# A change to a kernel

A Trainium2 kernel in Tile. Each change is traced through the code before it is run; then its result is given, and at the end why.

## The inputs

From the reference program:

~~~python
D_MODEL = 1024
BATCH = 1
SEQ = 256
DEPTH = 2
GRID_W = 64
CTX_LEN = 256
CHUNK = 128
Q_BLOCK = 128
EPS = 1e-6
ROPE_BASE = 10000.0
ML_HEADS = 4
ML_DQK = D_MODEL // (2 * ML_HEADS)
ML_DV = D_MODEL // (2 * ML_HEADS)
RET_HEADS = 4
RET_DQK = D_MODEL // (2 * RET_HEADS)
RET_DV = D_MODEL // (2 * RET_HEADS)
DA_HEADS = 8
DA_DHEAD = D_MODEL // (2 * DA_HEADS)
DA_DV = 2 * DA_DHEAD
N_GROUPS = 4
EXPERTS_PER_GROUP = 8
N_EXPERTS = N_GROUPS * EXPERTS_PER_GROUP
TOP_K = 2
D_EXPERT = D_MODEL // 2
MOE_BLOCK = 256
N_EVEN = (DEPTH + 1) // 2
N_ODD = DEPTH // 2
EVEN_SPLITS = (ML_HEADS * ML_DQK, ML_HEADS * ML_DQK, ML_HEADS * ML_DV, ML_HEADS * ML_DV,
               2 * ML_HEADS, 2 * ML_HEADS,
               RET_HEADS * RET_DQK, RET_HEADS * RET_DQK, RET_HEADS * RET_DV, RET_HEADS * RET_DV)
EVEN_IN = sum(EVEN_SPLITS)
EVEN_SPLIT_IDX = tuple(int(s) for s in np.cumsum(EVEN_SPLITS)[:-1])
EVEN_MIX_W = ML_HEADS * ML_DV + RET_HEADS * RET_DV
F32 = jnp.float32
~~~

The reference program's inputs, by name, type and shape:

~~~text
x: float32 [1, 256, 1024]
c: float32 [1, 1024]
ctx: float32 [1, 256, 1024]
c_ctx: float32 [1024]
w_mod: float32 [2, 1024, 6144]
b_mod: float32 [2, 6144]
norm1_g: float32 [2, 1024]
norm2_g: float32 [2, 1024]
w_in_even: float32 [1, 1024, 4112]
ml_gate_b: float32 [1, 2, 2, 4]
ml_norm_g: float32 [1, 4, 128]
ret_log_decay: float32 [1, 2, 4]
ret_norm_g: float32 [1, 4, 128]
w_out_even: float32 [1, 1024, 1024]
w_in_odd: float32 [1, 1024, 3072]
da_lambda: float32 [1, 4, 64]
da_norm_g: float32 [1, 8, 128]
w_out_odd: float32 [1, 1024, 1024]
router_g_w: float32 [2, 1024, 4]
router_g_b: float32 [2, 4]
router_e_w: float32 [2, 1024, 32]
router_e_b: float32 [2, 32]
w1: float32 [2, 32, 1024, 512]
w3: float32 [2, 32, 1024, 512]
w2: float32 [2, 32, 512, 1024]
final_norm_g: float32 [1024]
~~~

## The kernel

This version passes the check below. Parts that the changes do not touch are left out, as marked.

~~~python
import itertools
import math
from contextlib import ExitStack
import numpy as np
import concourse.bass as bass
import concourse.tile as tile
from concourse import mybir
from concourse._compat import with_exitstack
F32 = mybir.dt.float32
F32R = mybir.dt.float32r
BF16 = mybir.dt.bfloat16
I32 = mybir.dt.int32
# ... lines 13 to 19 left out
CAP = 64
NEXP = 32
LAM_INIT = 0.8 - 0.6 * math.exp(-0.3)
def _tables():
# ... lines 24 to 28 left out
    cols["iota"] = np.broadcast_to(np.arange(1, CAP + 1, dtype=f), (128, CAP))
# ... lines 30 to 55 left out
    off, at = {}, 0
# ... lines 57 to 63 left out
def tile_backbone(ctx, tc, x, c, ctx_in, c_ctx, w_mod, b_mod, norm1_g, norm2_g, w_in_even, ml_gate_b,
# ... lines 65 to 72 left out
        if DBG is not None and name in DBG:
            nc.sync.dma_start(DBG[name], ap)
    def open_pool(name, bufs=1, side="left", space=None):
# ... lines 76 to 79 left out
    slots, once = [0, 0, 0], []
    keep = open_pool("keep")
# ... lines 82 to 261 left out
        for half in range(2):
# ... lines 263 to 287 left out
        for half in range(2):
# ... lines 289 to 350 left out
        nt = t1 - t0
# ... lines 352 to 372 left out
    class Router:
# ... lines 374 to 405 left out
        def part(self, i0, tiles, banks, m2, rows, pool, pp, lgp, vh, vl, acc):
            m, q = len(tiles), 1 if tiles[0] < 2 else 0
            last = i0 + m == self.nt
# ... lines 409 to 419 left out
            if last:
# ... lines 421 to 426 left out
            for half in range(2):
                hs = slice(512 * half, 512 * half + 512)
                for i, j in enumerate(tiles):
# ... lines 430 to 433 left out
                    end = last and half and i == m - 1
# ... lines 435 to 462 left out
                    v = self.v[:, i] if last else pool.tile([128, 8, 128], F32, tag="vk", bufs=1, name="vk")
# ... lines 464 to 469 left out
                    if not last:
                        self.low(i0 + i, v)
            def filler(src):
                if last:
# ... lines 474 to 510 left out
        def finish(self, rk, idle):
            nt, selb, eg, e = self.nt, self.selb, self.eg, self.e
            for i in range(nt):
                for q in range(i):
                    mm(rk[:, i, :], lhsT=ones_b.to_broadcast([128, 128]), rhs=selb[:, q, :], start=(q == 0), stop=False)
                mm(rk[:, i, :], lhsT=stri_b, rhs=selb[:, i, :], start=(i == 0), stop=True)
            for i in range(nt):
                mm(rk[:, nt, :], lhsT=ones_b.to_broadcast([128, 128]), rhs=selb[:, i, :], start=(i == 0), stop=(i == nt - 1))
            gst, post, got = gs[:, 0:nt], pos[:, 0:nt], go[:, 0:nt]
            V.scalar_tensor_tensor(post, rk[:, 0:nt, :], 1.0, selb[:, 0:nt], op0=ALU.add, op1=ALU.mult)
            for i in range(nt):
                busy(idle, pos[:, i, :], 208)
            def st(name):
                return keep.tile([128, nt], F32, tag=f"r_{name}", name=name)
            def gates():
                V.tensor_scalar(ovf, rk[:, nt, :], CAP + 0.5, None, op0=ALU.is_ge)
                g1, g2 = st("g1"), st("g2")
                V.tensor_reduce(g1, eg, axis=AX.X, op=ALU.add)
                V.scalar_tensor_tensor(g1, e, 1.0, g1, op0=ALU.add, op1=ALU.mult)
                V.reciprocal(g1, g1)
                V.tensor_tensor(g2, e, g1, op=ALU.mult)
                V.tensor_tensor(gst, gst, g1.unsqueeze(2).to_broadcast([128, nt, 32]), op=ALU.mult)
                for i in range(nt):
                    V.scalar_tensor_tensor(gst[:, i], self.sec[:, i], g2[:, i:i + 1], gst[:, i], op0=ALU.mult, op1=ALU.add)
                V.scalar_tensor_tensor(got, post, CAP + 0.5, gst, op0=ALU.is_ge, op1=ALU.mult)
            self.gates = gates
    def row(vec, q, hl, pool, pp, name):
        r = pool.tile([128, D], F32, tag=name, name=name)
        for half, ps in bcast_row(vec, q, hl, pp, "ps"):
            S.activation(r[:, 512 * half:512 * half + 512], ps, AF.Copy)
        return r
    def moe(l, tiles, rt, ahead):
        nt = len(tiles)
        nT = 128 * nt
        nq = 2 if nt == 4 else 1
        vh, vl = rt.vh, rt.vl
        pool = open_pool(f"moe{l}")
        pp = open_pool(f"moeps{l}", space=PSUM)
        w1v = w1[l].rearrange("e (p k) f -> e p k f", k=8)
        w3v = w3[l].rearrange("e (p k) f -> e p k f", k=8)
        w2v = w2[l].rearrange("e (p k) d -> e p k d", k=4)
        sel, xgs, NTMP = {}, {}, 3
        mpool = [open_pool(f"moea{l}")]
        def space(tag, pool=pool):
            return pool.tile([128, 2048], F32R, tag=tag, name="w0")
        at = state["slot"] % len(slots)
        slots[:] = slots[at:] + slots[:at]
        state["slot"] = 0
        slots.append(lambda: space("ws"))
        once[:] = slots
        del once[[n for n, at in enumerate(once) if at == 0][-1]]
        once.insert(7, lambda: space("xg1"))
        extra = [lambda: space("m", mpool[0]), lambda: space("yhl")]
        once.insert(9, extra.pop(l))
        once.insert(11, extra.pop())
        def prep(eg):
            es = slice(4 * eg, 4 * eg + 4)
            sel[eg] = pool.tile([128, nt, 4, CAP], F32R, tag="Pm", bufs=1, name="Pm")
            xgs[eg] = pool.tile([128, 8, 4 * CAP], F32, tag=f"xg{eg % 2}", bufs=1, name="xg")
            return V.tensor_tensor(sel[eg], iota.unsqueeze(1).unsqueeze(1).to_broadcast([128, nt, 4, CAP]),
                                   pos[:, 0:nt, es].unsqueeze(3).to_broadcast([128, nt, 4, CAP]), op=ALU.is_equal)
        def bank(shape, name):
            return pp.tile(shape, F32, tag="x", bufs=4, name=name)
        def gather(eg, kk):
            Pm, xg = sel[eg], xgs[eg]
            pg = bank([128, 2, 4 * CAP], "ga")
            for r in range(2):
                k = 2 * kk + r
                for i in range(nt):
                    rhs = Pm[:, i].rearrange("p e s -> p (e s)")
                    if eg == 0 and i >= nt - 2:
                        mm(pg[:, r, :], lhsT=rt.v[:, i - nt + 2, k, :], rhs=rhs.bitcast(F32), start=(i == 0), stop=(i == nt - 1))
                        continue
                    mm(pg[:, r, :], lhsT=vh[i][:, k, :], rhs=rhs, start=(i == 0), stop=False)
                    mm(pg[:, r, :], lhsT=vl[i][:, k, :], rhs=rhs, start=False, stop=(i == nt - 1))
            S.activation(xg[:, 2 * kk:2 * kk + 2, :], pg, AF.Copy)
        def gated(p):
            Pg = pool.tile([128, nt, 2, CAP], F32, tag="Pg", name="Pg")
            for i in range(nt):
                for q in range(2):
# ... lines 591 to 601 stand in the diff
            return Gm, gsl
        def scatter(Gm, yhl, half, final=False):
            yh, yl = yhl[:, 0, half], yhl[:, 1, half]
            hs = slice(512 * half, 512 * half + 512)
            for i, j in enumerate(tiles):
                sc = bank([128, 512], "sc")
                mm(sc, lhsT=Gm[:, i, :], rhs=yh, start=True, stop=False)
                mm(sc, lhsT=Gm[:, i, :], rhs=yl, start=False, stop=True)
                if nq == 1:
                    V.tensor_tensor(h[j][:, hs], sc, h[j][:, hs], op=ALU.add)
                    yield
                    continue
                tmp = mpool[0].tile([128, 512], F32, tag="tmp", bufs=NTMP, name="tmp")
                V.tensor_tensor(tmp, sc, m5s[0][:, 1 if j < 2 else 0, hs], op=ALU.mult)
                (V if final and half else G).tensor_tensor(h[j][:, hs], h[j][:, hs], tmp, op=ALU.add)
                if final:
                    square(half, j)
                yield
        def square(half, j):
            junk = pool.tile([128, 512], F32, tag="g", bufs=1, name="junk")
            S.activation(junk, h[j][:, 512 * half:512 * half + 512], AF.Square, accum_out=ssq[:, half, j:j + 1])
        m5s = []
        def start():
            mpool.pop().release()
            mpool.append(open_pool(f"moeb{l}"))
            hl = split_rows(mpool[0], msb2, ("tmp", "tmp"), NTMP)
            m5 = mpool[0].tile([128, nq, D], F32, name="m5")
            m5s.append(m5)
            for q in range(nq):
                for half in range(2):
                    ps = bank([128, 512], "bcps")
                    mm(ps, lhsT=sel2[:, 2 + half, q:q + 1].to_broadcast([128, 128]), rhs=hl, start=True, stop=True)
                    S.activation(m5[:, q, 512 * half:512 * half + 512], ps, AF.Copy)
        srcs = []
        late = 2 if nq == 1 else 0
        for e in range(0, NEXP + late, 2):
            if e < NEXP:
                for q in range(2):
                    for half in range(2):
                        srcs += [(w[e + q, :, 4 * half:4 * half + 4, :], (4, 512)) for w in (w1v, w3v)]
            if late <= e < NEXP:
                for kk in range(2):
                    srcs += [(w2v[e + q - late, :, 2 * kk:2 * kk + 2, :], (2, 1024)) for q in range(2)]
        for half in range(late):
            for kk in range(2):
                srcs.append((w2v[NEXP - 2:NEXP, :, 2 * kk:2 * kk + 2, 512 * half:512 * half + 512].rearrange("e p k d -> p e k d"),
                             (2, 2, 512)))
        loaded = []
        def fetch(n):
            for _ in range(min(n, len(srcs))):
                loaded.append(wslot(*srcs.pop(0)))
        def take():
            if not loaded:
                fetch(1)
            return loaded.pop(0)
        def count_overflow():
            novf = pool.tile([128, 1], F32, tag="novf", bufs=1, name="novf")
            V.tensor_reduce(novf, ovf, axis=AX.X, op=ALU.add)
            novi = pool.tile([128, 1], I32, tag="novi", bufs=1, name="novi")
            V.tensor_copy(novi, novf)
            return nc.values_load(novi[0:1, 0:1], min_val=0, max_val=nT * 2 // (CAP + 1))
        def overflow(n_ov):
            ob = pool.tile([128, nt, 128], F32, tag="Pm", bufs=1, name="ob")[:, :, 0:32]
            km = pool.tile([128, 1], F32, tag="okm", bufs=1, name="okm")
            oh = pool.tile([128, 32], F32, tag="Pg", name="ooh")
            eid = pool.tile([128, 1], I32, tag="oid", bufs=1, name="oid")
            gcol = pool.tile([128, nt], F32, tag="ogc", bufs=1, name="ogc")
            def oslot(src):
                v = mpool[0].tile([128, 512], F32, tag="tmp", bufs=NTMP, name="ow")
                nc.sync.dma_start(v, src)
                return v
            with tc.For_i(0, n_ov, 1):
                V.tensor_tensor(oh, ovf, cost, op=ALU.mult)
                V.tensor_reduce(km, oh, axis=AX.X, op=ALU.max)
                V.tensor_scalar(oh, oh, km, None, op0=ALU.is_equal)
                V.tensor_tensor(ovf, ovf, oh, op=ALU.subtract)
                V.tensor_scalar(km, km, -1.0, float(NEXP), op0=ALU.mult, op1=ALU.add)
                V.tensor_copy(eid, km)
                V.tensor_tensor(ob, go[:, 0:nt, :], oh.unsqueeze(1).to_broadcast([128, nt, 32]), op=ALU.mult)
                V.tensor_reduce(gcol, ob, axis=AX.X, op=ALU.add)
                ev = nc.values_load(eid[0:1, 0:1], engines=(mybir.EngineType.SP,), min_val=0, max_val=NEXP - 1)
                for i, j in enumerate(tiles):
# ... lines 684 to 690 left out
                            T.transpose(pt[:, kk, :], vs[:, 4 * half + kk, :], ident)
                        S.activation(xt[:, 4 * half:4 * half + 4, :], pt, AF.Copy)
                    pa = pp.tile([128, 512], F32, tag="f1", bufs=2, name="opa")
                    pb = pp.tile([128, 512], F32, tag="f1", bufs=2, name="opb")
                    for k in range(8):
                        for wv, ps in ((w1v, pa), (w3v, pb)):
                            w = oslot(wv[bass.ds(ev, 1), :, k, :].squeeze(0))
                            mm(ps, lhsT=xt[:, k, :], rhs=w, start=(k == 0), stop=(k == 7))
                    gg = mpool[0].tile([128, 512], F32, tag="tmp", bufs=NTMP, name="og")
                    S.activation(gg, pa, AF.Silu)
                    V.tensor_tensor(gg, gg, pb, op=ALU.mult)
                    gps = bank([128, 4, 128], "ogt")
                    gv = gg.rearrange("s (p k) -> s k p", k=4)
                    for k in range(4):
                        T.transpose(gps[:, k, :], gv[:, k, :], ident)
                    gT = pool.tile([128, 8, 256], F32, tag="xg1", name="ogT").rearrange("p a b -> p (a b)")[:, 0:512].rearrange("p (a b) -> p a b", a=4)
                    S.activation(gT, gps, AF.Copy)
                    y = [pp.tile([128, 512], F32, tag="y", bufs=2, name="oy") for _ in range(2)]
                    for k in range(4):
                        for half in range(2):
                            w = oslot(w2v[bass.ds(ev, 1), :, k, 512 * half:512 * half + 512].squeeze(0))
                            mm(y[half], lhsT=gT[:, k, :], rhs=w, start=(k == 0), stop=(k == 3))
                    for half in range(2):
                        hs = slice(512 * half, 512 * half + 512)
                        tmp = mpool[0].tile([128, 512], F32, tag="tmp", bufs=NTMP, name="otmp")
                        V.scalar_tensor_tensor(tmp, y[half], gcol[:, i:i + 1], m5s[0][:, cq, hs], op0=ALU.mult, op1=ALU.mult)
                        V.tensor_tensor(h[j][:, hs], h[j][:, hs], tmp, op=ALU.add)
        def pe_order():
            order = tc.manual_schedule(engines={mybir.EngineType.PE})
            order.__enter__()
            return order
        def up(p, q, gg):
            xg = xgs[p // 2]
            o1, o3 = (64, 0) if q == 0 else (0, 64)
            f1 = pp.tile([128, 512], F32, tag="f1", bufs=2, name="f1")
            xsl = slice((2 * (p % 2) + q) * CAP, (2 * (p % 2) + q + 1) * CAP)
            for half in range(2):
                if p == 0 and q == 0 and half:
                    for kk in (2, 3):
                        gather(0, kk)
                    with tc.issue_after(chosen.ins):
                        for i in range(nt - 2, nt):
                            rt.low(i, rt.v[:, i - nt + 2])
                wa, wb = take(), take()
                for kk in range(4):
                    k = 4 * half + kk
                    mm(f1[o1:o1 + 64, :], lhsT=xg[:, k, xsl], rhs=wa[:, kk, :], start=(k == 0), stop=(k == 7),
                       tile_position=(0, o1))
                    mm(f1[o3:o3 + 64, :], lhsT=xg[:, k, xsl], rhs=wb[:, kk, :], start=(k == 0), stop=(k == 7),
                       tile_position=(0, o3))
            S.activation(gg[o3:o3 + 64, :], f1[o1:o1 + 64, :], AF.Silu)
            V.tensor_tensor(gg[o3:o3 + 64, :], gg[o3:o3 + 64, :], f1[o3:o3 + 64, :], op=ALU.mult)
        def turn_hidden(gg, tag):
            gps = bank([128, 4, 128], "gt")
            gv = gg.rearrange("s (p k) -> s k p", k=4)
            for k in range(4):
                T.transpose(gps[:, k, :], gv[:, k, :], ident)
            if tag == "g":
                gT = pool.tile([128, 512], F32, tag="g", name="gT")
            else:
                gT = pool.tile([128, 2048], F32R, tag=tag, name="gT").bitcast(F32)[:, 0:512]
            gT = gT.rearrange("p (a b) -> p a b", a=4)
            S.activation(gT, gps, AF.Copy)
            return gT
        def y_banks():
            return [pp.tile([128, 512], F32, tag="y", bufs=2, name="y") for _ in range(2)]
        def down(gT, y):
            for kk in range(2):
                ws = [take(), take()]
                for half in range(2):
                    for r in range(2):
                        k = 2 * kk + r
                        for q in range(2):
                            mm(y[half][64 * q:64 * q + 64, :], lhsT=gT[:, k, 64 * q:64 * q + 64],
                               rhs=ws[q][:, r, 512 * half:512 * half + 512], start=(k == 0), stop=(k == 3),
                               tile_position=(0, 64 * q))
        def down_part(gT, y, half, kk):
            w = take()
            for r in range(2):
                k = 2 * kk + r
# ... lines 771 to 778 stand in the diff
                S.activation(yh, y[half], AF.Copy, scale=gsl)
                V.scalar_tensor_tensor(yl, y[half], gsl, yh.bitcast(F32), op0=ALU.mult, op1=ALU.subtract)
                return
            t = mpool[0].tile([128, 512], F32, tag="tmp", bufs=NTMP, name="tmp")
            V.scalar_tensor_tensor(t, y[half], gsl, m5s[0][:, 0, 512 * half:512 * half + 512], op0=ALU.mult, op1=ALU.mult)
            S.activation(yh, t, AF.Copy)
            V.tensor_tensor(yl, t, yh.bitcast(F32), op=ALU.subtract)
        order = pe_order()
        fetch(12)
        rt.finish(pp.tile([128, nt + 1, 32], F32, tag="f1", bufs=2, name="rank"), bank([128, 512], "idle"))
        chosen = prep(0)
        with tc.issue_after(chosen.ins):
            rt.gates()
        for kk in range(2):
            gather(0, kk)
        npair = NEXP // 2
        ng = npair // 2
        def run(items):
            for _ in items:
                pass
        def some(n):
            for _ in range(n):
                next(pend, None)
        def rest():
            idle = bank([128, 512], "idle")
            for _ in range(4):
                busy(idle, ident[:, 0:32], 352)
        if nq == 2:
            pend = iter(())
            for p in range(npair):
                eg, pi = p // 2, p % 2
                Pg = gated(p)
                gg = pool.tile([128, 512], F32, tag="g", bufs=1, name="g")
                more = eg < ng - 1
                if pi == 0 and more:
                    prep(eg + 1)
                if p == 1:
                    n_ov = count_overflow()
                for q in range(2):
                    up(p, q, gg)
                if p == 1:
                    start()
                some(nt // 2)
                if more:
                    gather(eg + 1, 2 * pi)
                some(nt - 1)
                gT = turn_hidden(gg, "g")
                some(1)
                if more:
                    gather(eg + 1, 2 * pi + 1)
                run(pend)
                Gm, gsl = spread(Pg)
                y = y_banks()
                down(gT, y)
                if p == npair - 1:
                    rest()
                    ahead()
                yhl = split_y()
                for half in range(2):
                    scaled(y, yhl, gsl, half)
                pend = itertools.chain(*[scatter(Gm, yhl, half, p == npair - 1) for half in range(2)])
        else:
            gg = Pg = None
            for p in range(npair):
                eg, pi = p // 2, p % 2
                more = eg < ng - 1
                before, gates = gg, Pg
                gg = pool.tile([128, 512], F32, tag="g", bufs=1, name="g")
                if pi == 0 and more:
                    prep(eg + 1)
                if p == 1:
                    n_ov = count_overflow()
                up(p, 0, gg)
                if p:
                    gT = turn_hidden(before, "yhl")
                up(p, 1, gg)
                if p == 1:
                    start()
                if p:
                    Gm, gsl = spread(gates)
                    y = y_banks()
                    down(gT, y)
                    yhl = split_y()
                    for half in range(2):
                        scaled(y, yhl, gsl, half)
                Pg = gated(p)
                if more:
                    gather(eg + 1, 2 * pi)
# ... lines 867 to 884 stand in the diff
        order = pe_order()
        if nq == 1:
            for j in tiles:
                square(0, j)
            run(scatter(Gm, yhl, 1))
            for j in tiles:
                square(1, j)
        else:
            run(pend)
            idle = bank([128, 512], "idle")
            for j in tiles[0:2]:
                busy(idle, h[j][:, 992:1024], 320)
        order.__exit__(None, None, None)
        pp.release()
        mpool.pop().release()
        pool.release()
    def out_proj(W, z, acc, acctag, out, ready=None, filler=None, kept=None, keeps=None):
        banks = [acc.tile([128, 512], F32, tag=acctag, name="oacc") for _ in z]
        for k in range(8):
            while ready is not None and not ready(k):
                yield (next(filler) if filler else 0.0) or 0.5
            hi, lo = kept[k] if kept else W.take()
            if keeps is not None:
                keeps.append((hi, lo))
            for d, (t0, ah, al) in zip(banks, z):
                sl = slice(t0, t0 + 128)
                mm(d, lhsT=ah[:, k, sl], rhs=hi, start=(k == 0), stop=False)
                mm(d, lhsT=ah[:, k, sl], rhs=lo, start=False, stop=False)
                mm(d, lhsT=al[:, k, sl], rhs=hi, start=False, stop=(k == 7))
            if k < 7:
                yield 0.7 * len(banks)
        for at, d in zip(out, banks):
            at.append(d)
        yield 0.7 * len(banks)
    dk_scale = 128.0 ** -0.5
    NS, NC0, NE0, NC1 = 10, 5, 2, 4
    wsp = open_pool("wsplit")
    rowp = open_pool("rows0")
    accp = open_pool("acc0", bufs=4, space=PSUM)
    pp = open_pool("ps0", bufs=3, space=PSUM)
    mpp = open_pool("mp0", bufs=1, space=PSUM)
    pool = open_pool("p0", side="right")
    modp = open_pool("modp", side="right")
    def s2k(name):
        return pool.tile([128, 512], F32, tag="s2k", bufs=NS, name=name)
    sh0 = modp.tile([128, 2, 8], F32, name="sh0")
    a10 = modp.tile([128, 2, 8], F32, name="a10")
    def t8(tag, name):
        return pool.tile([128, 4, 512], F32, tag="q8" + tag, name=name)
    sel4 = modp.tile([128, 4], F32, name="sel4")
    idv = ident.rearrange("p (v s q) -> p v s q", v=2, s=2)
    V.tensor_tensor(sel4.rearrange("p (v q) -> p v q", v=2), idv[:, :, 0, 0:2], idv[:, :, 1, 0:2], op=ALU.add)
    junk = [t8("a", "nt_a").rearrange("p (j a) b -> p j (a b)", j=2)[:, j, :] for j in range(2)]
    src = norm_tokens(modp, junk, modp.tile([128, 4, 128], F32, name="dg"), pp, "ps")
    we = w_in_even[0]
    W = Weights(wsp, by_columns(we, (0, 512, 1024, 1536, 2064, 2576, 3088, 3600)))
    def space0(kk):
        return pool.tile([128, 4, 512], F32, tag=("q8e", "q8f", "AT", "q8b", "q8c", "q8d")[kk % 6], name="wm")
    wq = [mod_load(0, space0)]
    prow = modp.tile([128, 2, 512], F32, tag="gm", bufs=2, name="prow")[0:48, 0, 0:128]
    nc.sync.dma_start(prow[0:16, :], norm1_g.rearrange("l (k p) -> (l k) p", p=128))
    nc.sync.dma_start(prow[16:20, :], ml_norm_g[0])
    nc.sync.dma_start(prow[20:24, :], ret_norm_g[0])
    nc.sync.dma_start(prow[24:32, :], da_norm_g[0])
    nc.sync.dma_start(prow[32:48, :], b_mod[0, 0:2 * D].rearrange("(k p) -> k p", p=128))
    W.load(1)
    wq += [mod_load(1, space0), mod_load(2, space0)]
    W.load(1)
    uh, ul = split_tokens()
    def norm_columns():
        pt = pp.tile([128, 48], F32, tag="ps", name="pct")
        T.transpose(pt, prow, ident[0:48, 0:48])
        V.tensor_copy(pcol, pt)
        V.tensor_scalar(pcol[:, 40:48], pcol[:, 40:48], 1.0, None, op0=ALU.add)
    def quarter(qd):
        two = [next(src) for _ in range(2)]
        if qd == 0:
            norm_columns()
        mod_quarter(qd, wq[qd], mpp, "mp", pp, sel4, sh0, a10)
        if qd == 0:
# ... lines 965 to 1011 left out
    def gates():
# ... lines 1013 to 1058 left out
        done.add("gates")
# ... lines 1060 to 1079 left out
    def ml_head(hh):
        yield 0.0, 0.0, "gates"
# ... lines 1082 to 1085 left out
        for d in range(2):
# ... lines 1087 to 1099 left out
            run = None
            for n, j in enumerate(order[d]):
                if run is None:
                    V.tensor_scalar(dm[:, j:j + 1], dm[:, j:j + 1], 0.0, None, op0=ALU.max)
                    V.tensor_scalar(bm[:, j:j + 1], bm[:, j:j + 1], 0.0, None, op0=ALU.max)
                else:
                    V.tensor_tensor(dm[:, j:j + 1], dm[:, j:j + 1], run, op=ALU.max)
                    if n < 3:
                        V.tensor_tensor(bm[:, j:j + 1], bm[:, j:j + 1], run, op=ALU.max)
                run = bm[:, j:j + 1]
# ... lines 1110 to 1324 left out
    def gate_task():
        yield 0.0, 0.0, "mk"
        yield from gates()
# ... lines 1328 to 1464 left out
        for half in range(2):
            yield from chunk("k", full, True, True, half)
            yield from chunk("q", (256, 512), True, True, half)
        for half in range(2):
# ... lines 1469 to 1566 left out
    for half in range(2):
        hs = slice(512 * half, 512 * half + 512)
        G.tensor_tensor(o[:, 1, hs], h[3][:, hs], fg[:, hs], op=ALU.mult)
    for half in range(2):
# ... lines 1571 to 1599 left out
~~~

## The check

Each version is built for the chip and then run in the instruction-level simulator with its race detector on. The run must end, and the outputs must be finite and agree with the reference within bounds. A version can fail by a data race, a semaphore race, a deadlock, NaN or inf, wrong values, a read of memory that it has not written, or a refusal by the build. The simulator fills memory that was never written with NaN and refuses most reads of bytes that still belong to an earlier tile. Tile gives a tile its slot at its first write; tiles of one tag take their slots in the order in which the code first writes them, while other ready work may be reordered; a deadlock over slots is found when the kernel is built.

## Change 1, to the kernel above

~~~diff
--- before.py
+++ after.py
@@ -591,11 +591,14 @@
                     e = 2 * p + q
                     V.tensor_scalar(Pg[:, i, q, :], iota, pos[:, i, e:e + 1], gs[:, i, e:e + 1], op0=ALU.is_equal, op1=ALU.mult)
             return Pg
-        def spread(Pg):
+        def spread(Pg, last=False):
             gtp = bank([128, nt, 128], "gg")
             for i in range(nt):
                 T.transpose(gtp[:, i, :], Pg[:, i].rearrange("p e s -> p (e s)"), ident)
-            Gm = pool.tile([128, nt, 128], F32R, tag="Gm", name="Gm")
+            if last:
+                Gm = pool.tile([128, nt, 4, CAP], F32R, tag="Pm", bufs=1, name="Gl")[:, :, 0:2].rearrange("p t e s -> p t (e s)")
+            else:
+                Gm = pool.tile([128, nt, 128], F32R, tag="Gm", name="Gm")
             S.activation(Gm, gtp, AF.Sign)
             gsl = pool.tile([128, 1], F32, tag="gsl", name="gsl")
             V.tensor_reduce(gsl, gtp.rearrange("p a b -> p (a b)"), axis=AX.X, op=ALU.add)
@@ -771,8 +774,8 @@
                 for q in range(2):
                     mm(y[half][64 * q:64 * q + 64, :], lhsT=gT[:, k, 64 * q:64 * q + 64], rhs=w[:, q, r, :],
                        start=(k == 0), stop=(k == 3), tile_position=(0, 64 * q))
-        def split_y():
-            return pool.tile([128, 2, 2, 512], F32R, tag="yhl", bufs=1, name="yhl")
+        def split_y(tag="yhl"):
+            return pool.tile([128, 2, 2, 512], F32R, tag=tag, bufs=1, name="yhl")
         def scaled(y, yhl, gsl, half):
             yh, yl = yhl[:, 0, half], yhl[:, 1, half]
             if nq == 2:
@@ -867,18 +870,22 @@
                     gather(eg + 1, 2 * pi + 1)
                 if p == npair - 1:
                     gT = turn_hidden(gg, "xg0")
-                if p:
+                if 0 < p < npair - 1:
                     for half in range(2):
                         run(scatter(Gm, yhl, half))
-            Gm, gsl = spread(Pg)
+            before = Gm, yhl
+            Gm, gsl = spread(Pg, True)
             y = y_banks()
-            yhl = split_y()
+            yhl = split_y("xg1")
             for half in range(2):
                 for kk in range(2):
                     down_part(gT, y, half, kk)
                     if half and not kk:
                         run(scatter(Gm, yhl, 0))
                 scaled(y, yhl, gsl, half)
+                if not half:
+                    for n in range(2):
+                        run(scatter(*before, n))
             rest()
         order.__exit__(None, None, None)
         overflow(n_ov)
~~~

### Trace

**Step 1. The hunks.**
- Hunk 1: `spread` gains `last`. With it, `Gm` is a new tile "Gl" on tag "Pm" (bufs=1), shape [128, nt, 4, CAP] F32R, viewed as `[:, :, 0:2]` and regrouped to "p t (e s)".
- Hunk 2: `split_y` takes a tag, default "yhl". Shape [128, 2, 2, 512] F32R, bufs=1.
- Hunk 3, in the `nq == 1` branch only: the scatter of pair 14, once issued at p = 15, leaves the loop. `before` keeps the old `Gm, yhl`. The last `Gm` goes to tag "Pm", the last `yhl` to tag "xg1". The deferred scatter runs after `scaled(y, yhl, gsl, 0)`. It touches PSUM tags "x" and "y", and `h[j]`.

**Step 2. Which branch and which numbers.** `nq = 2 if nt == 4 else 1`. With SEQ = 256 the other call most plausibly has nt = 2; the call sites are left out. `npair` = 16, `ng` = 8. The `nq == 2` branch calls `spread(Pg)` and `split_y()` with defaults and is unchanged.

**Step 3. The loop by hand.**
- p = 0: `0 < p` is false, no scatter, as before.
- p = 1: `spread(gates)` of pair 0, `down`, `split_y()`, scatter of pair 0.
- p = 8: scatter of pair 7.
- p = 14: scatter of pair 13; `eg` = 7, so `more` is false.
- p = 15: `Gm, yhl` of pair 14 are built, and the scatter is skipped.

After the loop `before` is rebound from `gg` to pair 14's tiles; its last use as `gg` was `turn_hidden(before, "yhl")`. `scatter(*before, n)` expands to `scatter(Gm14, yhl14, n)` for n = 0, 1 under `if not half`, once. Pair 15 half 0 is scattered at `half and not kk`, half 1 after `overflow`. Each of the 16 pairs is added once per half.

**Step 4. Is the view of "Gl" well formed?** In [128, nt, 4, 64], e steps 64 elements and s steps 1, so e = 0:2 with s forms 128 contiguous elements; t steps 256. The view is [128, nt, 128], equal to `gtp`. `S.activation(Gm, gtp, AF.Sign)` writes exactly that view from PSUM, with the same F32R output as "Gm". `lhsT=Gm[:, i, :]` reads 128 contiguous columns at offset 256·i elements, all written. Elements e = 2:4 are never read.

**Step 5. Is the "Pm" slot free for "Gl"?** The previous tile is `sel[7]`, made by `prep(7)` at p = 12 and read by `gather(7, 0..1)` at p = 12 and `gather(7, 2..3)` at p = 13. All readers precede the write in program order. The shape equals that of `sel`, so the slot does not grow.

**Step 6. Is the "xg1" slot free for the last `yhl`?** `xg` is 8 × 256 × 4 = 8192 bytes; `yhl` is 2 × 2 × 512 × 4 = 8192 bytes. The previous tile is `xgs[7]` (7 % 2 = 1), last read by `up(15, 1, gg)`. The weight slot `space("xg1")` sits in `once`; it has to be used and released before `xgs[1]` is gathered at p = 0, and `wslot` is left out. `gT` is on "xg0" and does not collide. The first write in `scaled(…, 0)` follows the release of `xgs[7]`.

**Step 7. Do the deferred tiles survive?** `Gm14` is on tag "Gm" and `yhl14` on "yhl". No new tile of either tag is made between p = 15 and the deferred scatter, because hunk 3 diverts both. `gsl` is a single-slot tag, and pair 14's was consumed by `scaled` at p = 15. `y_banks()` reuses the two "y" slots after the same `scaled` calls. `t` on "tmp" is short-lived. The `sc` banks on "x" (bufs=4) are each released by their `V.tensor_tensor` add, which follows `scaled(…, 0)` in program order and needs only earlier work. The adds into `h[j]` change order, which moves rounding only. No cycle arises here.

**Step 8. How long do "Gl" and the new `yhl` live?** The tail reads:
`order.__exit__(None, None, None)`, `overflow(n_ov)`, `order = pe_order()`, then `run(scatter(Gm, yhl, 1))` under `if nq == 1`.
That last scatter reads `Gm[:, i, :]` and `yhl[:, 0, 1]`, `yhl[:, 1, 1]`. These names now denote "Gl" on "Pm" and the tile on "xg1". Both stay live across the whole of `overflow`. Before the change they were on "Gm" and "yhl", tags the printed lines of `overflow` do not use.

**Step 9. Does `overflow` need those slots?** It allocates
`ob = pool.tile([128, nt, 128], F32, tag="Pm", bufs=1, name="ob")` and
`gT = pool.tile([128, 8, 256], F32, tag="xg1", name="ogT")`.
Tag "Pm" has one slot. `ob` is first written inside `tc.For_i(0, n_ov, 1)` by `V.tensor_tensor(ob, go[:, 0:nt, :], …)`, and needs the slot at that write. The slot is held by "Gl", whose release depends on the matmuls of `scatter(Gm, yhl, 1)`, placed after the loop.

**Step 10. Can the scatter be moved ahead of the loop to free the slot?** The matmuls alone read "Gl" and `yhl`. They need nt = 2 `sc` banks of the four on "x", but the loop body takes tiles of the same tag (`bank([128, 4, 128], "ogt")`). Tiles of one tag are first written in code order, so "ogt" is written before any later `sc`. Inside the body, `ob` feeds `gcol`, and "ogT" needs the "xg1" slot for `S.activation(gT, gps, AF.Copy)`.

The chain with real tiles: with nt = 2 the body takes at least two "ogt" banks, plus `pt`, whose allocation is left out. The post-loop `sc` matmuls are kept after the dynamic loop by that order of first writes, so the tensor engine does not reach them until the body is complete. The body cannot complete without writing `ob`. Writing `ob` needs "Pm", and "Pm" is released only by those `sc` matmuls. The cycle is closed.

A second cycle has the same form: "ogT" needs "xg1", held by `yhl` until the same scatter; the down matmuls of the body read "ogT".

**Step 11. Does a trip count of zero help?** `n_ov` comes from `nc.values_load`, so it is unknown at build time. The body is scheduled and its tiles are given slots whatever the data, so the cycle exists even where no expert overflows.

**Step 12. Remaining places.** `split_y("xg1")` passes bufs=1, matching `xgs` on that tag. No tag grows, so SBUF and PSUM totals stay the same. The new operands are SBUF for `lhsT` and `rhs`, and PSUM to SBUF for the activation, all legal.

**Step 13. Weighing.** Steps 3 to 7 close: the view, the sizes and the deferred scatter are sound. Steps 8 to 11 leave a fault certain on every schedule: single-slot tags "Pm" and "xg1" are held across `overflow` by tiles read after it, while the loop body needs both. This is a deadlock over slots and is met at build, before any simulation. Less likely is that the builder reports it as lack of space, or hands the slot over and the last scatter reads another tile's bytes. The forecast is a deadlock found when the kernel is built.

Verdict before the run: it deadlocks (chance of passing: 6 in 100).

### Result

The version deadlocked.

~~~text
DeadlockException: Deadlock detected!
Tile x2_11860 (needed by I-11861, InstDMACopy from kernel.py::1568) is waiting for a slot of tag 'x2' (without tag= or offset=, a tile's tag is its name) of pool 'keep' (bufs=1); all of that tag's slots are held by x2_8986.
Tile ob_11591 (needed by I-11596, BassTileLoopBlock from kernel.py::676) is waiting for a slot of tag 'Pm' of pool 'moe1' (bufs=1); all of that tag's slots are held by Gl_11518.
If the tiles on a line above must be live at the same time, raise bufs= for their tag or give some of them another tag.
  line 1603, in kernel: with tile.TileContext(nc) as tc:
~~~

## Trying a fix

Steps 8 to 10 found it: `ob_11591`, for the loop block at line 676, waits for the one "Pm" slot of `moe1`, held by `Gl_11518`; `x2_11860` likely waits behind it. Pair 14 must borrow "Pm" and "xg1", because it ends before `overflow`.

~~~diff
--- before.py
+++ after.py
@@ -859,8 +859,8 @@
                     start()
                 if p:
-                    Gm, gsl = spread(gates)
+                    Gm, gsl = spread(gates, p == npair - 1)
                     y = y_banks()
                     down(gT, y)
-                    yhl = split_y()
+                    yhl = split_y("xg1" if p == npair - 1 else "yhl")
                     for half in range(2):
                         scaled(y, yhl, gsl, half)
@@ -875,7 +875,7 @@
                         run(scatter(Gm, yhl, half))
             before = Gm, yhl
-            Gm, gsl = spread(Pg, True)
+            Gm, gsl = spread(Pg)
             y = y_banks()
-            yhl = split_y("xg1")
+            yhl = split_y()
             for half in range(2):
                 for kk in range(2):
~~~

`sel[7]` is last read at p = 13 and `xgs[7]` by `up(15, 1, gg)`, so both slots are free for pair 14. Its scatter precedes `overflow`, which then gets "Pm" and "xg1". Pair 15 takes "Gm" and "yhl" after pair 13's scatter and pair 14's `down`. No tag grows. The remaining risk is a fault that the deadlock hid, such as the order of "x" banks or a left-out use of a tag; it seems small. Chance of passing: 88 in 100.

The patched version passed the check.

The pass confirms that the swap removes the slot wait and that the check meets no second fault; it was not run on a chip. The patch cures the fault for the check. It keeps the deferred scatter and gives up only the borrowed tags of pair 15, which pair 14 now takes. "Pair 14 must borrow" is too strong: another free tag for `ob` was not tried. That `x2_11860` waits behind it rested on left-out code. Each hunk of the patch changes both tags and both were run together, so the run does not show whether the move off "xg1" was needed on its own.

## Why change 1 failed

The rule that decides the case is in the message: tiles of one tag that are live together need more `bufs` or another tag. Here a tile read after `overflow(n_ov)` sat on a tag with one slot that `overflow` itself takes. In the earlier passing kernel `ob` followed only `sel` tiles on that tag, and the last of them was read by `gather(7, 3)`, long before the loop.

On a chip. The build stops while the instructions are being ordered, so no program exists and nothing reaches a chip.

The trace in hindsight. Steps 8 and 9 decided it. Step 9's "needs the slot at that write" is false: the message has the loop block itself waiting, so the loop cannot start. Step 7's "The adds into `h[j]` change order" is also false: `scatter(*before, n)` adds pair 14 to both halves before either half of pair 15 is added, as before the change. Step 1 says that the deferred scatter touches the PSUM tag "y", which is false as well: the `nq == 1` path of `scatter` takes only "sc" banks on "x", and its operands lie in SBUF. Step 2 guessed nt = 2; the message confirms only that the `nq == 1` branch runs in 'moe1'. Step 6 rested on the left-out `wslot`, and step 10 on left-out lines and a guess at scheduling. The second cycle, "ogT" against `yhl` on "xg1", is not named in the message and was not run alone; the patched version does not have it. Step 13's doubts about a space refusal or a stale read are settled.

To carry over. When a change moves a tile onto a single-slot tag, find that tile's last reader, including code after the edited lines. Then list every tile of that tag taken after it and before that reader, including those of a dynamic loop whose trip count may be zero.
